# A change to a kernel

A Trainium2 kernel in Tile for eight cores. Each change is traced through the code before it is run; then its result is given, and at the end why.

## The inputs

From the reference program:

~~~python
D_MODEL = 2048
BATCH = 1
SEQ = 256
DEPTH = 2
HEAD_DIM = 128
N_HEADS = D_MODEL // HEAD_DIM
BLOCK = 128
GRID_W = 64
ROW_WIN = 8
COL_WIN = 16
A_HEADS = N_HEADS // 2
B_HEADS = N_HEADS // 2
DIFF_QK_DIM = HEAD_DIM // 2
LAMBDA_INIT = 0.2
C_HEADS = N_HEADS // 2
C_PATTERNS = ((128, 1), (512, 4), (2048, 16))
C_GROUPS = len(C_PATTERNS)
D_HEADS = N_HEADS // 2
D_KV_HEADS = D_HEADS // 4
D_HALF_WINDOW = 128
ROPE_THETA = 500000.0
ROPE_FRACTION = 4
RMS_EPS = 1e-6
NEG_INF = -1e30
EVEN_IN_WIDTHS = (
    A_HEADS * HEAD_DIM, A_HEADS * HEAD_DIM, A_HEADS * HEAD_DIM, A_HEADS * HEAD_DIM,
    B_HEADS * 2 * DIFF_QK_DIM, B_HEADS * 2 * DIFF_QK_DIM, B_HEADS * HEAD_DIM, B_HEADS * HEAD_DIM,
)
EVEN_OUT = A_HEADS * HEAD_DIM + B_HEADS * HEAD_DIM
ODD_OUT = C_HEADS * HEAD_DIM + D_HEADS * HEAD_DIM
kernel_name = "hybrid_natten_diff_dilated_swa_encoder"
_drawn_inputs = setup_float32
def setup_float32(seed: int = 0) -> dict:
    key = jax.random.key(0)
    ks = jax.random.split(key, 16)
    d = D_MODEL
    def nrm(k, shape, scale):
        return jax.random.normal(k, shape, jnp.float32) * scale
    even_in = sum(EVEN_IN_WIDTHS)
    odd_in = sum(ODD_IN_WIDTHS)
    return {
        "x": nrm(ks[0], (BATCH, SEQ, D_MODEL), 1.0),
        "l0_pre_g": 1.0 + nrm(ks[1], (d,), 0.05),
        "l0_w_in": nrm(ks[2], (d, even_in), d ** -0.5),
        "l0_rpb": nrm(ks[3], (A_HEADS, 2 * ROW_WIN - 1, 2 * COL_WIN - 1), 0.5),
        "l0_lam_q1": nrm(ks[4], (DIFF_QK_DIM,), 0.1),
        "l0_lam_k1": nrm(ks[5], (DIFF_QK_DIM,), 0.1),
        "l0_lam_q2": nrm(ks[6], (DIFF_QK_DIM,), 0.1),
        "l0_lam_k2": nrm(ks[7], (DIFF_QK_DIM,), 0.1),
        "l0_subln_g": 1.0 + nrm(ks[8], (HEAD_DIM,), 0.05),
        "l0_w_out": nrm(ks[9], (EVEN_OUT, d), EVEN_OUT ** -0.5),
        "l0_post_g": 1.0 + nrm(ks[10], (d,), 0.05),
        "l1_pre_g": 1.0 + nrm(ks[11], (d,), 0.05),
        "l1_w_in": nrm(ks[12], (d, odd_in), d ** -0.5),
        "l1_sink": nrm(ks[13], (D_HEADS,), 1.0),
        "l1_w_out": nrm(ks[14], (ODD_OUT, d), ODD_OUT ** -0.5),
        "l1_post_g": 1.0 + nrm(ks[15], (d,), 0.05),
    }
def setup_float32(seed=0):
    import zlib
    import numpy as np
    out = dict(_drawn_inputs(seed))
    spreads = {}
    factors = {'l1_sink': 8.0}
    for name, (base, spread) in spreads.items():
        noise = np.random.default_rng([zlib.crc32(name.encode()), seed]).standard_normal(out[name].shape)
        drawn = base * np.exp(spread * noise) if base else spread * noise
        out[name] = jnp.asarray(drawn.astype(out[name].dtype))
    for name, factor in factors.items():
        out[name] = (out[name] * factor).astype(out[name].dtype)
    return out
def setup_inputs():
    return {k: jnp.asarray(v).astype(jnp.bfloat16) for k, v in setup_float32(0).items()}
~~~

## The kernel

This version passes the check below. Parts that the changes do not touch are left out, as marked.

~~~python
from contextlib import ExitStack
import numpy as np
import ml_dtypes
import concourse.bass as bass
from concourse import mybir
from concourse.replica_groups import get_dma_mask_from_physical, logical_to_physical_core_id
from concourse.libnrt import PhysicalAddress
BF = mybir.dt.bfloat16
F32 = mybir.dt.float32
AF = mybir.ActivationFunctionType
ALU = mybir.AluOpType
AX = mybir.AxisListType
ALL = ("core_a", "core_b", "hbm")
COLS = ("hbm", "core_a", "core_b")
GROUPS = [list(range(8))]
EPS = 1e-6
NEG = -1e30
SC = 128.0 ** -0.5
POOL = [mybir.EngineType.Pool]
def input_shard_spec():
    return {
        "l0_rpb": (ALL, None, None),
# ... lines 23 to 35 left out
    half = rd // 2
# ... lines 37 to 52 left out
    def tiles(ok):
        return np.where(ok, 0.0, NEG).astype(np.float32).reshape(2, 128, -1).transpose(1, 0, 2).reshape(128, -1)
# ... lines 55 to 57 left out
    col = tiles((kc >= start) & (kc < start + 16))[:, :256]
# ... lines 59 to 64 left out
def _route(arm, rank):
    base = arm.logical - arm.logical % 8
    phys = logical_to_physical_core_id(base + rank, arm.node_id_4)
    to = PhysicalAddress.from_phys(phys)
    mask = get_dma_mask_from_physical(arm.pa.phys, phys)
    return dict(pid=to.pnc, routing_id=to.rid, dma_engine_mask=mask), bin(mask).count("1")
def _engines_from(arm, rank):
    base = arm.logical - arm.logical % 8
    phys = logical_to_physical_core_id(base + rank, arm.node_id_4)
    return bin(get_dma_mask_from_physical(phys, arm.pa.phys)).count("1")
def kernel(tc, ins, outs):
# ... lines 76 to 89 left out
    c1_d = nc.inline_tensor(bf(np.concatenate([cos1, sin1, mask_rest], axis=1)), name="c_one")
# ... lines 91 to 100 left out
    ):
        chain, gate_on = [], []
        sync_dep = mybir.DependencyInfo(mybir.DependencyClass.Sync, mybir.DependencyReason.DATA)
        def bulk(out_, in_, depth=4):
            d = nc.sync.dma_start(out=out_, in_=in_)
            if len(chain) >= depth:
                tc.add_manual_dep(d.ins, chain[-depth].ins.name, sync_dep, reason="few bulk loads in flight")
            while gate_on:
                tc.add_manual_dep(d.ins, gate_on.pop().ins.name, sync_dep, reason="leave the queues to the exchange")
            chain.append(d)
            return d
        xh = ap_.tile([128, 2, 1024], BF, name="xh")
# ... lines 113 to 116 left out
        ident = cp.tile([128, 128], BF, name="ident")
        nc.scalar.dma_start(out=ident[:], in_=id_d[:])
        grow = cp.tile([18, 128], BF, name="grow")
# ... lines 120 to 127 left out
        kt_v = nc.vector.snap((pid_v // 2) * 2)
# ... lines 129 to 132 left out
        REUSE = {"kc2": "kb0", "qc2": "qb0", "gd": "ka0", "gc": "qa0", "vc0": "gb0", "vc1": "vb0", "vc2": "ga0", "qc1": "va0"}
        def load_block(name, src, col, width=256, off=None, depth=4):
            t = wp.tile([128, 8, width], BF, name=name, tag=REUSE.get(name, name))
            v = src.rearrange("(k p) c -> p k c", p=128)
            for h in range(2):
                ks = slice(4 * h, 4 * h + 4)
                bulk(t[:, ks], v[:, ks, bass.ds((col_s if off is None else off) + col, width)], depth)
            blocks[name] = t
# ... lines 141 to 143 left out
        c0 = cp.tile([128, 4 * 128 + 3 * 256], BF, name="c0")
# ... lines 145 to 147 left out
        def load_wout(src, name, order):
            t = wp.tile([128, 16, 256], BF, name=name, tag="wo")
            v = src.rearrange("(k p) c -> p k c", p=128)
            for h in order:
                bulk(t[:, 4 * h:4 * h + 4], v[:, 4 * h:4 * h + 4], 2)
            return t
        wo0 = load_wout(ins["l0_w_out"], "wo0", (0, 1, 2, 3))
        c1 = cp.tile([128, 7 * 256], BF, name="c1")
        bulk(c1[:], c1_d[:], 2)
        C = 3 * 8 * 128
# ... lines 158 to 164 left out
        def load_l1(n, dep=3):
            if n in ("kd", "vd"):
                load_block(n, ins["l1_w_in"], D0 + 1024 + (256 if n == "vd" else 0), 128, kv_s, dep)
            else:
                load_block(n, ins["l1_w_in"], l1cols[n], depth=dep)
        for n in ("kd", "qd", "kc0"):
            load_l1(n, 2)
        jr, r0, r1, ones = (c0[:, i * 128:(i + 1) * 128] for i in range(4))
# ... lines 173 to 175 left out
        epsc = cp.tile([128, 1], F32, name="epsc")
        nc.vector.memset(epsc[:], EPS)
        rcv0 = [ap_.tile([128, 2, 256], BF, name="rcv0%d" % i) for i in range(4)]
        rcv1 = [ap_.tile([128, 2, 256], BF, name="rcv1%d" % i) for i in range(7)]
        ssr = ap_.tile([128, 2], F32, name="ssr")
        big = ap_.tile([128, 2, 8, 256], BF, name="big")
        mixall = [big[:, 0], big[:, 1]] + [ap_.tile([128, 8, 256], BF, name="mixall%d" % i)[:] for i in (2, 3)]
        fin = big[:].rearrange("p a b c -> p (a b c)").rearrange("p (t r f) -> p t r f", t=2, r=8)
        yall = ap_.tile([128, 2, 4, 256], BF, name="yall")
        st0 = ap_.tile([128, 8, 6], F32, name="st0")
        st1 = ap_.tile([128, 2, 8, 1], F32, name="st1")
        def mm(*a, **k):
            return nc.tensor.matmul(*a, **k)
        def tr(*a, **k):
            return nc.tensor.transpose(*a, **k)
        def rstd_of(dst, src, scale):
            nc.scalar.activation(out=dst, in_=src, func=AF.Ln, scale=scale, bias=epsc[:])
            nc.scalar.activation(out=dst, in_=dst, func=AF.Exp, scale=-0.5)
        def bcast_rows(col, name, dt=BF):
            ps = ppt.tile([128, 256], F32, name="pt")
            for t in range(2):
                dg = wk.tile([128, 128], BF, name="diag")
                nc.vector.tensor_scalar(out=dg[:], in0=ident[:], scalar1=col[:, t:t + 1], scalar2=None, op0=ALU.mult)
                mm(ps[:, t * 128:(t + 1) * 128], lhsT=ones, rhs=dg[:], start=True, stop=True)
            return ps
        def rows(col, name):
            ps = bcast_rows(col, name)
            o = ap_.tile([128, 256], BF, name=name)
            nc.vector.tensor_copy(out=o[:], in_=ps[:])
            return o
        PARITY = ("vc1", "vc2")
        SHARED = ("kd", "vd")
        def mm_block(ps, name, h, which):
            w = blocks[name]
            sl = slice(0, 128) if which is None else bass.ds(which, 128)
            if name.startswith("v"):
                for t in range(2):
                    tok = slice(t, 256, 2) if name in PARITY else slice(t * 128, (t + 1) * 128)
                    for k in range(8):
                        mm(ps[:, t * 128:(t + 1) * 128], lhsT=h[:, k, tok], rhs=w[:, k, sl], start=(k == 0), stop=(k == 7))
            else:
                for k in range(8):
                    mm(ps, lhsT=w[:, k, sl], rhs=h[:, k], start=(k == 0), stop=(k == 7))
        class Piece:
            def __init__(self, cc, sem, names, h, rcv, tag):
                self.cc, self.sem, self.names, self.h, self.rcv, self.tag = cc, sem, names, h, rcv, tag
            def other(self, j):
                if j == 0:
                    self.pso = ppj.tile([128, 2, 256], F32, name="pj")
                n = self.names[j]
                mm_block(self.pso[:, j], n, self.h, None if n in SHARED else oth_t)
                if j == 1:
                    self.snd = wk.tile([128, 2, 256], BF, name="snd", bufs=3)
                    nc.scalar.copy(out=self.snd[:], in_=self.pso[:])
            def own(self, j):
                if j == 0:
                    self.ps = ppj.tile([128, 2, 256], F32, name="pj")
                if self.names[j] not in SHARED:
                    mm_block(self.ps[:, j], self.names[j], self.h, own_t)
            def swap(self, extra=None):
                for arm in tc.SwitchCoreId(POOL, n=128):
                    route, _ = _route(arm, (arm.logical % 8) ^ 1)
                    self.cc.remote_dma(self.rcv[:], self.snd[:], remote_sem=self.sem, **route)
                    if extra:
                        self.cc.remote_dma(extra[0][:], extra[1][:], remote_sem=self.sem, **route)
                self.cc.wait_inc(self.sem, 32 if extra else 16, acquire=[self.rcv[:]] + ([extra[0][:]] if extra else []))
            def add(self, j=None):
                if not hasattr(self, "raw"):
                    self.raw = ap_.tile([128, 2, 256], BF, name="raw" + self.tag)
                if j is None and self.names[0] not in SHARED:
                    nc.vector.tensor_tensor(out=self.raw[:], in0=self.ps[:], in1=self.rcv[:], op=ALU.add)
                    return
                for i in range(2) if j is None else (j,):
                    mine = self.snd if self.names[i] in SHARED else self.ps
                    nc.vector.tensor_tensor(out=self.raw[:, i], in0=mine[:, i], in1=self.rcv[:, i], op=ALU.add)
        def rope_in(raw, cos, sin):
            c = wk.tile([128, 2, 256], BF, name="rc")
            s = wk.tile([128, 2, 256], BF, name="rs")
            bc = lambda a: a.unsqueeze(1).to_broadcast([128, 2, 256])
            nc.vector.tensor_tensor(out=s[:], in0=raw[:], in1=bc(sin), op=ALU.mult)
            nc.vector.tensor_tensor(out=c[:], in0=raw[:], in1=bc(cos), op=ALU.mult)
            return c, s
        def rope_out(cs, rot, name):
            o = ap_.tile([128, 2, 256], BF, name=name)
            p2 = ppt.tile([128, 2, 256], F32, name="pt")
            mm(p2[:], lhsT=rot, rhs=cs[1][:], start=True, stop=True)
            nc.vector.tensor_tensor(out=o[:], in0=p2[:], in1=cs[0][:], op=ALU.add)
            return o
        def gate(raw, rb, name, between=None):
            z = ap_.tile([128, 256], BF, name=name + "z")
            nc.vector.tensor_tensor(out=z[:], in0=raw, in1=rb, op=ALU.mult)
            zl = ap_.tile([128, 256], BF, name=name + "zl")
            nc.vector.tensor_scalar(out=zl[:], in0=z[:], scalar1=-85.0, scalar2=None, op0=ALU.max)
            for f in between or ():
                f()
            e = ap_.tile([128, 256], F32, name=name + "e")
            nc.scalar.activation(out=e[:], in_=zl[:], func=AF.Exp, scale=-1.0)
            nc.scalar.activation(out=e[:], in_=e[:], func=AF.Ln, bias=1.0)
            g = ap_.tile([128, 256], BF, name=name)
            nc.scalar.activation(out=g[:], in_=e[:], func=AF.Exp, scale=-1.0)
            if between is not None:
                return g, z
            gate_out((g, z))
            return g
        def gate_out(gz):
            nc.vector.tensor_tensor(out=gz[0][:], in0=gz[0][:], in1=gz[1][:], op=ALU.mult)
        def transpose_p(p, rcol, name):
            pt = ppt.tile([128, 2, 256], BF, name="pt")
            s = ap_.tile([128, 2, 256], BF, name=name)
            for kt in range(2):
                for qt in range(2):
                    tr(pt[:, kt, qt * 128:(qt + 1) * 128], p[:, qt, kt * 128:(kt + 1) * 128], ident[:])
            for kt in range(2):
                nc.vector.tensor_scalar(out=s[:, kt], in0=pt[:, kt], scalar1=rcol[:, kt:kt + 1], scalar2=None, op0=ALU.mult)
            return s
        def exp_rows(s, negm, scale, name):
            p = ap_.tile([128, 2, 256], BF, name=name)
            z = ap_.tile([128, 2], F32, name=name + "z")
            for qt in range(2):
                nc.scalar.activation(out=p[:, qt], in_=s[:, qt], func=AF.Exp, bias=negm[:, qt:qt + 1], scale=scale, accum_out=z[:, qt:qt + 1])
            return p, z
        def scale_rows(dst, p, col):
            for qt in range(2):
                nc.vector.tensor_scalar(out=dst[:, qt], in0=p[:, qt], scalar1=col[:, qt:qt + 1], scalar2=None, op0=ALU.mult)
        def share_mix(cc, sem, dst, src):
            cc.remote_dma_broadcast_einops(dst, src[:], remote_sem=sem, repeat="R p f -> S p R f")
            cc.wait_inc(sem, 16, acquire=[dst])
        ctx.enter_context(tc.manual_schedule(engines={mybir.EngineType.PE, mybir.EngineType.DVE, mybir.EngineType.Activation}))
        warm = ap_.tile([128, 512], BF, name="warm")
        nc.vector.memset(warm[:], 0.0)
        def keep_warm(n, after=None, width=512):
            rhs = warm[:] if after is None else after
            wps = ppj.tile([128, 512], F32, name="pj")
            for _ in range(n):
                mm(wps[:, 0:width], lhsT=warm[:, 0:128], rhs=rhs, start=True, stop=True)
        sq2 = ap_.tile([128, 2], F32, name="sq2")
        for t in range(2):
            ja = wk.tile([128, 1024], BF, name="ja", bufs=1)
            nc.scalar.activation(out=ja[:], in_=xh[:, t], func=AF.Square, accum_out=sq2[:, t:t + 1])
        keep_warm(8)
        h0 = ap_.tile([128, 8, 256], BF, name="h0", tag="h0")
        xT = ap_.tile([128, 8, 256], BF, name="xT")
        gcol = cp.tile([128, 18], F32, name="gcol")
        for b in range(2):
            ps = ppt.tile([128, 4, 256], BF, name="pt")
            for k in range(4):
# ... lines 322 to 324 left out
                if b == 0 and k == 0:
                    gps = ppo.tile([128, 18], BF, name="po")
# ... lines 327 to 332 left out
        with tc.collective(replica_groups=GROUPS, shared_outs=[t[:] for t in (*rcv0, ssr, big, st0, yall)], sems=11) as cc:
# ... lines 334 to 342 left out
            braw = cp.tile([128, 2, 256], BF, name="braw")
# ... lines 344 to 350 left out
            ssx = ap_.tile([128, 2], F32, name="ssx")
            nc.vector.tensor_tensor(out=ssx[:], in0=sq2[:], in1=ssr[:], op=ALU.add)
            rc0 = ap_.tile([128, 2], F32, name="rc0")
            rstd_of(rc0[:], ssx[:], 1.0 / 2048.0)
            a.swap()
            lamv = cp.tile([128, 4, 64], BF, name="lamv")
            for i, n in enumerate(("l0_lam_q1", "l0_lam_k1", "l0_lam_q2", "l0_lam_k2")):
                nc.gpsimd.dma_start(out=lamv[:, i], in_=ins[n].partition_broadcast(128))
            sub = cp.tile([128, 1], BF, name="sub")
            nc.gpsimd.dma_start(out=sub[:], in_=ins["l0_subln_g"].unsqueeze(1))
            xg = ap_.tile([128, 8, 256], BF, name="xg")
# ... lines 362 to 364 left out
            rb0 = rows(rc0, "rb0")
            cosr = ap_.tile([128, 256], BF, name="cosr")
            sinr = ap_.tile([128, 256], BF, name="sinr")
# ... lines 368 to 378 left out
            for i in range(2):
                s = pps.tile([128, 2, 256], F32, name="s")
# ... lines 381 to 385 left out
            sink = cp.tile([128, 1], BF, name="sink")
            nc.gpsimd.dma_start(out=sink[:], in_=ins["l1_sink"].partition_broadcast(128))
            gpost1 = cp.tile([128, 256], BF, name="gpost1")
            nc.gpsimd.dma_start(out=gpost1[:], in_=ins["l1_post_g"].partition_broadcast(128))
            gg = cp.tile([128, 2], F32, name="gg")
            nc.vector.tensor_tensor(out=gg[:], in0=gcol[:, 16:18], in1=gcol[:, 8:16][:, bass.ds(kt_v, 2)], op=ALU.mult)
            c.other(0)
            pb, cb = [], []
            for i in range(2):
                m = wk.tile([128, 2], F32, name="m")
# ... lines 396 to 403 left out
            kqa = ap_.tile([128, 2, 256], BF, name="kqa")
            nc.vector.tensor_tensor(out=kqa[:], in0=b.raw[:], in1=rb0[:].unsqueeze(1).to_broadcast([128, 2, 256]), op=ALU.mult)
            d.other(0)
            s = pps.tile([128, 2, 256], F32, name="s")
# ... lines 408 to 411 left out
            lp = wk.tile([128, 2, 64], F32, name="lp")
            ls = wk.tile([128, 2], F32, name="ls")
            neglam = ap_.tile([128, 1], F32, name="neglam")
# ... lines 415 to 419 left out
            sub8 = ap_.tile([128, 1], F32, name="sub8")
# ... lines 421 to 423 left out
            m = wk.tile([128, 2], F32, name="m")
# ... lines 425 to 437 left out
            ptb = transpose_p(pb[0], rc0, "ptb")
            c.add(1)
            d.own(0)
            pta = transpose_p(pa, rc0, "pta")
            po = ppo.tile([128, 256], F32, name="po")
            for kt in range(2):
                mm(po[:], lhsT=c.raw[:, 1, kt * 128:(kt + 1) * 128], rhs=ptb[:, kt], start=(kt == 0), stop=(kt == 1))
            sq = wk.tile([128, 256], BF, name="sq")
            nc.scalar.activation(out=sq[:], in_=po[:], func=AF.Square)
            c.add(0)
            ga = gate(c.raw[:, 0], rb0[:], "ga", ())
            og = wk.tile([128, 256], F32, name="og")
            nc.vector.tensor_scalar(out=og[:], in0=po[:], scalar1=sub8[:], scalar2=None, op0=ALU.mult)
            d.own(1)
            ms = ppt.tile([128, 2], F32, name="pt")
            for t in range(2):
                mm(ms[:, t:t + 1], lhsT=sq[:, t * 128:(t + 1) * 128], rhs=ones[:, 0:1], start=True, stop=True)
            rcb = wk.tile([128, 2], F32, name="rcb")
            rstd_of(rcb[:], ms[:], 1.0 / 128.0)
            d.add(0)
            gb = gate(d.raw[:, 0], rb0[:], "gb", ((lambda: d.add(1)),))
            po = ppo.tile([128, 256], F32, name="po")
# ... lines 460 to 462 left out
            mixa = ap_.tile([128, 256], BF, name="mixa")
            nc.vector.tensor_tensor(out=mixa[:], in0=po[:], in1=ga[0][:], op=ALU.mult)
            share_mix(cc, cc.sems[4], mixall[0], mixa)
            rsb = bcast_rows(rcb, "rsb")
            ogr = wk.tile([128, 256], BF, name="ogr")
            nc.vector.tensor_tensor(out=ogr[:], in0=rsb[:], in1=og[:], op=ALU.mult)
            gate_out(gb)
            mixb = ap_.tile([128, 256], BF, name="mixb")
            nc.vector.tensor_tensor(out=mixb[:], in0=ogr[:], in1=gb[0][:], op=ALU.mult)
            for t in range(2):
                ts = slice(t * 128, (t + 1) * 128)
                cc.remote_dma_broadcast_einops(mixall[1][:, :, ts], mixb[:, ts], remote_sem=cc.sems[5 + t], repeat="R p f -> S p R f")
                cc.wait_inc(cc.sems[5 + t], 16, acquire=[mixall[1][:, :, ts]])
            keep_warm(12, pta[:])
            y = [ppj.tile([128, 2, 128], F32, name="pj") for _ in range(2)]
            zg = ap_.tile([128, 2, 2, 128], BF, name="zg")
            z = ap_.tile([128, 2, 2, 128], BF, name="z")
            prod = ap_.tile([128, 2, 3, 2, 128], BF, name="prod")
            stp = ppt.tile([128, 6], F32, name="pt")
            xoT = xT[:, bass.ds(kt_v, 2)]
            col2 = lambda a: a.unsqueeze(2).to_broadcast([128, 2, 128])
            for t in range(2):
                for half in range(2):
                    for i in range(2):
                        for r in range(8):
                            mm(y[t][:, i], lhsT=wo0[:, 8 * half + r, i * 128:(i + 1) * 128], rhs=mixall[half][:, r, t * 128:(t + 1) * 128], start=(half == 0 and i == 0 and r == 0), stop=(half == 1 and i == 1 and r == 7))
            for t in range(2):
                ts = slice(t * 128, (t + 1) * 128)
                if t == 0:
                    nc.vector.tensor_tensor(out=zg[:, t], in0=y[t][:], in1=col2(gg[:]), op=ALU.mult)
                nc.vector.tensor_tensor(out=z[:, t], in0=y[t][:], in1=col2(gcol[:, 16:18]), op=ALU.mult)
                nc.scalar.activation(out=prod[:, t, 0], in_=y[t][:], func=AF.Square)
                nc.vector.tensor_tensor(out=prod[:, t, 1], in0=z[:, t], in1=xoT[:, :, ts], op=ALU.mult)
                nc.scalar.activation(out=prod[:, t, 2], in_=z[:, t], func=AF.Square)
                if t:
                    nc.vector.tensor_tensor(out=zg[:, t], in0=y[t][:], in1=col2(gg[:]), op=ALU.mult)
                if t:
                    sts = ap_.tile([128, 6], F32, name="sts")
                    for j in range(3):
                        for u in range(2):
                            for i in range(2):
                                mm(stp[:, 2 * j + u:2 * j + u + 1], lhsT=prod[:, u, j, i], rhs=ones[:, 0:1], start=(i == 0), stop=(i == 1))
                    nc.vector.tensor_copy(out=sts[:], in_=stp[:])
                    share_mix(cc, cc.sems[7], st0[:], sts)
                for arm in tc.SwitchCoreId(POOL, n=128):
                    me = arm.logical % 8
                    for peer in range(me % 2, 8, 2):
                        route, _ = _route(arm, peer)
                        cc.remote_dma(yall[:, t, me // 2], zg[:, t].rearrange("p c f -> p (c f)"), remote_sem=cc.sems[9 + t], **route)
                    total = sum(_engines_from(arm, r) for r in range(me % 2, 8, 2))
                    cc.wait_inc(cc.sems[9 + t], total, acquire=[yall[:, t]])
            keep_warm(8, prod[:, 1].rearrange("p a b c -> p (a b c)")[:, 0:512])
        st = ap_.tile([128, 6], F32, name="st")
        nc.vector.reduce_sum(out=st[:], in_=st0[:].rearrange("p r s -> p s r"), axis=AX.X)
        ry = ap_.tile([128, 2], F32, name="ry")
        rstd_of(ry[:], st[:, 0:2], 1.0 / 2048.0)
        ryp = bcast_rows(ry, "ryb")
        ryb = ap_.tile([128, 256], BF, name="ryb")
        nc.scalar.copy(out=ryb[:], in_=ryp[:])
        keep_warm(9, ryb[:], 256)
        h1 = ap_.tile([128, 8, 256], BF, name="h1", tag="h0")
        yv = yall[:].rearrange("p t r (c f) -> p (r c) t f", c=2)
        h1v = h1[:].rearrange("p k (t f) -> p k t f", t=2)
        rv = ryb[:].rearrange("p (t f) -> p t f", t=2).unsqueeze(1).to_broadcast([128, 2, 2, 128])
        for k in range(0, 8, 2):
            ht = wk.tile([128, 2, 2, 128], BF, name="ht")
            nc.vector.tensor_tensor(out=ht[:], in0=yv[:, k:k + 2], in1=rv, op=ALU.mult)
            last = nc.vector.tensor_tensor(out=h1v[:, k:k + 2], in0=ht[:], in1=xg[:, k:k + 2].rearrange("p k (t f) -> p k t f", t=2), op=ALU.add)
        gate_on.append(last)
        for n in ("qc0", "kc1", "qc1", "kc2", "qc2", "vd", "gd", "vc0", "gc", "vc1", "vc2"):
            load_l1(n)
        wo1 = load_wout(ins["l1_w_out"], "wo1", (2, 3, 0, 1))
        def masked_scores(q, k, mask):
            s = pps.tile([128, 2, 256], F32, name="s")
            for qt in range(2):
                mm(s[:, qt], lhsT=q(qt), rhs=k, start=True, stop=False)
                mm(s[:, qt], lhsT=ident[:], rhs=mask[qt], start=False, stop=True)
            return s
        mg = ap_.tile([128, 3, 2], F32, name="mg")
        zc = ap_.tile([128, 3, 2], F32, name="zc")
        pc = [None] * 3
        def dilated_scores(g, kq):
            n = 128 if g else 256
            if g:
                s = pps.tile([128, 2, 128], F32, name="s")
# ... lines 548 to 554 left out
            p = ap_.tile([128, 2, n], BF, name="pc%d" % g)
# ... lines 556 to 558 left out
        with tc.collective(replica_groups=GROUPS, shared_outs=[t[:] for t in (*rcv1, st1)] + [mixall[2], mixall[3], big[:]], sems=14) as cc:
            names = (("kd", "qd"), ("kc0", "qc0"), ("kc1", "qc1"), ("kc2", "qc2"), ("vd", "gd"), ("vc0", "gc"), ("vc1", "vc2"))
            e, f, g, h, i_, j_, k_ = [Piece(cc, cc.sems[i], n, h1, rcv1[i], "1%d" % i) for i, n in enumerate(names)]
            e.snd = wk.tile([128, 2, 256], BF, name="snd", bufs=3)
            pse = [ppj.tile([128, 256], F32, name="pj") for _ in range(3)]
# ... lines 564 to 568 left out
            ss1 = ap_.tile([128, 2], F32, name="ss1")
            nc.vector.tensor_tensor(out=ss1[:], in0=st[:, 4:6], in1=ry[:], op=ALU.mult)
            nc.vector.scalar_tensor_tensor(out=ss1[:], in0=st[:, 2:4], scalar=2.0, in1=ss1[:], op0=ALU.mult, op1=ALU.add)
# ... lines 572 to 574 left out
            rc1 = ap_.tile([128, 2], F32, name="rc1")
            rstd_of(rc1[:], ss1[:], 1.0 / 2048.0)
            e.swap()
            f.other(0)
            rb1 = rows(rc1, "rb1")
            cos1r = ap_.tile([128, 256], BF, name="cos1r")
            sin1r = ap_.tile([128, 256], BF, name="sin1r")
# ... lines 582 to 585 left out
            rpt = ppt.tile([128, 2], F32, name="pt")
            for t in range(2):
                mm(rpt[:, t:t + 1], lhsT=rb1[0:1, t::2], rhs=ones[0:1, 0:1], start=True, stop=True)
            rc1p = ap_.tile([128, 2], F32, name="rc1p")
            nc.vector.tensor_copy(out=rc1p[:], in_=rpt[:])
            f.own(1)
            e.raw = ap_.tile([128, 2, 256], BF, name="raw10")
# ... lines 593 to 601 left out
            m = wk.tile([128, 2], F32, name="m")
# ... lines 603 to 606 left out
            es = wk.tile([128, 2], F32, name="es")
# ... lines 608 to 621 left out
            psz = ppt.tile([128, 2, 256], BF, name="pt")
            for i in range(2):
                for t in range(2):
                    tr(psz[:, t, i * 128:(i + 1) * 128], z[:, t, i], ident[:])
            x1 = ap_.tile([128, 2, 256], F32, name="x1", tag="prod")
# ... lines 627 to 644 left out
            mx = wk.tile([128, 2], F32, name="mx")
            nc.vector.tensor_tensor(out=mx[:], in0=mg[:, 0], in1=mg[:, 1], op=ALU.min)
            nc.vector.tensor_tensor(out=mx[:], in0=mx[:], in1=mg[:, 2], op=ALU.min)
            cw = ap_.tile([128, 3, 2], F32, name="cw")
# ... lines 649 to 654 left out
            po = ppo.tile([128, 256], F32, name="po")
# ... lines 656 to 662 left out
            mixd = ap_.tile([128, 256], BF, name="mixd")
# ... lines 664 to 676 left out
            for n in (1, 2):
                pt = ppt.tile([128, 2, 128], BF, name="pt")
                for t in range(2):
                    tr(pt[:, t], pc[n][:, t], ident[:])
                s = ap_.tile([128, 2, 128], BF, name="ptc%d" % n)
# ... lines 682 to 685 left out
            po = ppo.tile([128, 256], F32, name="po")
# ... lines 687 to 695 left out
            mixc = ap_.tile([128, 256], BF, name="mixc")
            nc.vector.tensor_tensor(out=mixc[:], in0=po[:], in1=gc[0][:], op=ALU.mult)
            for t in range(2):
                ts = slice(t * 128, (t + 1) * 128)
                cc.remote_dma_broadcast_einops(mixall[3][:, :, ts], mixc[:, ts], remote_sem=cc.sems[8 + t], repeat="R p f -> S p R f")
                cc.wait_inc(cc.sems[8 + t], 16, acquire=[mixall[3][:, :, ts]])
            y = [ppj.tile([128, 256], F32, name="pj") for _ in range(2)]
# ... lines 703 to 705 left out
            sy = ap_.tile([128, 2], F32, name="sy")
            yg = ap_.tile([128, 2, 256], F32, name="yg")
            sy2 = ap_.tile([128, 2], F32, name="sy2")
            r2 = ap_.tile([128, 2], F32, name="r2")
            x2 = ap_.tile([128, 2, 256], BF, name="x2")
            for t in range(2):
                for r in range(8):
                    mm(y[t][:], lhsT=mixall[3][:, r, t * 128:(t + 1) * 128], rhs=wo1[:, r], start=False, stop=(r == 7))
                jc = wk.tile([128, 256], BF, name="jc")
# ... lines 715 to 717 left out
            for t in range(2):
                c1_ = slice(t, t + 1)
                nc.vector.reduce_sum(out=sy2[:, c1_], in_=st1[:, t].rearrange("p r s -> p s r"), axis=AX.X)
                rstd_of(r2[:, c1_], sy2[:, c1_], 1.0 / 2048.0)
                nc.vector.scalar_tensor_tensor(out=x2[:, t], in0=yg[:, t], scalar=r2[:, c1_], in1=x1[:, t], op0=ALU.mult, op1=ALU.add)
# ... lines 723 to 734 left out
~~~

## The check

Each version is built for the chip and then run in the instruction-level simulator with its race detector on. The run must end, and the outputs must be finite and agree with the reference within bounds. A version can fail by a data race, a semaphore race, a deadlock, NaN or inf, wrong values, a read of memory that it has not written, or a refusal by the build. The simulator fills memory that was never written with NaN and refuses most reads of bytes that still belong to an earlier tile. Tile gives a tile its slot at its first write; tiles of one tag take their slots in the order in which the code first writes them, while other ready work may be reordered; a deadlock over slots is found when the kernel is built. The race detector takes semaphore waits and drains, with what follows from them, as order. Queue order serves between TensorE's matmuls and transposes, except in the row-tile case below; on another engine it does not order a compute instruction's write after an earlier compute instruction's read, whatever the distance. It also counts as data races, when nothing orders them, two engines on one PSUM bank and 32-partition quadrant, reads included; two matmuls from different row tiles of one tiling mode into one bank and quadrant; and two Pool instructions in which different Q7 cores both read or both write the same 16 partitions, the cores being counted from each operand's start partition. A wait on an engine's compute instruction covers its earlier compute instructions. Most reads of SBUF or PSUM bytes last written under another tensor's name are refused, padding included.

## Change 1, to the kernel above

~~~diff
--- before.py
+++ after.py
@@ -149,11 +149,11 @@
             t = wp.tile([128, 16, 256], BF, name=name, tag="wo")
             v = src.rearrange("(k p) c -> p k c", p=128)
             for h in order:
-                bulk(t[:, 4 * h:4 * h + 4], v[:, 4 * h:4 * h + 4], 2)
+                bulk(t[:, 4 * h:4 * h + 4], v[:, 4 * h:4 * h + 4], 3)
             return t
         wo0 = load_wout(ins["l0_w_out"], "wo0", (0, 1, 2, 3))
         c1 = cp.tile([128, 7 * 256], BF, name="c1")
-        bulk(c1[:], c1_d[:], 2)
+        bulk(c1[:], c1_d[:], 3)
         C = 3 * 8 * 128
         D0 = 3 * C + 1024
         kv_s = nc.sync.snap((pid_s // 4) * 128)
@@ -167,8 +167,8 @@
                 load_block(n, ins["l1_w_in"], D0 + 1024 + (256 if n == "vd" else 0), 128, kv_s, dep)
             else:
                 load_block(n, ins["l1_w_in"], l1cols[n], depth=dep)
-        for n in ("kd", "qd", "kc0"):
-            load_l1(n, 2)
+        for n in ("kd", "qd"):
+            load_l1(n, 3)
         jr, r0, r1, ones = (c0[:, i * 128:(i + 1) * 128] for i in range(4))
         cos0t, sin0t, maska = (c0[:, 512 + i * 256:512 + (i + 1) * 256] for i in range(3))
         cos1t, sin1t, maskn0, maskn1, maskd0, maskd1 = (c1[:, i * 256:(i + 1) * 256] for i in range(6))
@@ -181,25 +181,30 @@
         big = ap_.tile([128, 2, 8, 256], BF, name="big")
         mixall = [big[:, 0], big[:, 1]] + [ap_.tile([128, 8, 256], BF, name="mixall%d" % i)[:] for i in (2, 3)]
         fin = big[:].rearrange("p a b c -> p (a b c)").rearrange("p (t r f) -> p t r f", t=2, r=8)
-        yall = ap_.tile([128, 2, 4, 256], BF, name="yall")
+        yall = ap_.tile([128, 4, 2, 256], BF, name="yall")
         st0 = ap_.tile([128, 8, 6], F32, name="st0")
         st1 = ap_.tile([128, 2, 8, 1], F32, name="st1")
         def mm(*a, **k):
             return nc.tensor.matmul(*a, **k)
         def tr(*a, **k):
             return nc.tensor.transpose(*a, **k)
-        def rstd_of(dst, src, scale):
-            nc.scalar.activation(out=dst, in_=src, func=AF.Ln, scale=scale, bias=epsc[:])
-            nc.scalar.activation(out=dst, in_=dst, func=AF.Exp, scale=-0.5)
-        def bcast_rows(col, name, dt=BF):
+        def rstd_of(src, scale, name, f32=True, bf16=True, n=2):
+            l = ap_.tile([128, n], F32, name=name + "l")
+            nc.scalar.activation(out=l[:], in_=src, func=AF.Ln, scale=scale, bias=epsc[:])
+            res = []
+            for want, dt in ((bf16, BF), (f32, F32)):
+                if want:
+                    o = ap_.tile([128, n], dt, name=name + ("b" if dt == BF else "f"))
+                    nc.scalar.activation(out=o[:], in_=l[:], func=AF.Exp, scale=-0.5)
+                    res.append(o)
+            return res[::-1] if len(res) == 2 else res[0]
+        def bcast_rows(colb):
             ps = ppt.tile([128, 256], F32, name="pt")
             for t in range(2):
-                dg = wk.tile([128, 128], BF, name="diag")
-                nc.vector.tensor_scalar(out=dg[:], in0=ident[:], scalar1=col[:, t:t + 1], scalar2=None, op0=ALU.mult)
-                mm(ps[:, t * 128:(t + 1) * 128], lhsT=ones, rhs=dg[:], start=True, stop=True)
+                mm(ps[:, t * 128:(t + 1) * 128], lhsT=colb[:, t:t + 1].to_broadcast([128, 128]), rhs=ident[:], start=True, stop=True)
             return ps
-        def rows(col, name):
-            ps = bcast_rows(col, name)
+        def rows(colb, name):
+            ps = bcast_rows(colb)
             o = ap_.tile([128, 256], BF, name=name)
             nc.vector.tensor_copy(out=o[:], in_=ps[:])
             return o
@@ -268,25 +273,28 @@
             nc.vector.tensor_scalar(out=zl[:], in0=z[:], scalar1=-85.0, scalar2=None, op0=ALU.max)
             for f in between or ():
                 f()
-            e = ap_.tile([128, 256], F32, name=name + "e")
+            g = (ap_.tile([128, 256], BF, name=name), z, zl, ap_.tile([128, 256], F32, name=name + "e"))
+            if between is not False:
+                gate_act(g)
+            return g
+        def gate_act(g):
+            g, z, zl, e = g
             nc.scalar.activation(out=e[:], in_=zl[:], func=AF.Exp, scale=-1.0)
             nc.scalar.activation(out=e[:], in_=e[:], func=AF.Ln, bias=1.0)
-            g = ap_.tile([128, 256], BF, name=name)
             nc.scalar.activation(out=g[:], in_=e[:], func=AF.Exp, scale=-1.0)
-            if between is not None:
-                return g, z
-            gate_out((g, z))
-            return g
         def gate_out(gz):
             nc.vector.tensor_tensor(out=gz[0][:], in0=gz[0][:], in1=gz[1][:], op=ALU.mult)
-        def transpose_p(p, rcol, name):
+        def transpose_p(p, rcol, name, act=False):
             pt = ppt.tile([128, 2, 256], BF, name="pt")
             s = ap_.tile([128, 2, 256], BF, name=name)
             for kt in range(2):
                 for qt in range(2):
                     tr(pt[:, kt, qt * 128:(qt + 1) * 128], p[:, qt, kt * 128:(kt + 1) * 128], ident[:])
             for kt in range(2):
-                nc.vector.tensor_scalar(out=s[:, kt], in0=pt[:, kt], scalar1=rcol[:, kt:kt + 1], scalar2=None, op0=ALU.mult)
+                if act:
+                    nc.scalar.mul(out=s[:, kt], in_=pt[:, kt], mul=rcol[:, kt:kt + 1])
+                else:
+                    nc.vector.tensor_scalar(out=s[:, kt], in0=pt[:, kt], scalar1=rcol[:, kt:kt + 1], scalar2=None, op0=ALU.mult)
             return s
         def exp_rows(s, negm, scale, name):
             p = ap_.tile([128, 2, 256], BF, name=name)
@@ -301,6 +309,11 @@
             cc.remote_dma_broadcast_einops(dst, src[:], remote_sem=sem, repeat="R p f -> S p R f")
             cc.wait_inc(sem, 16, acquire=[dst])
         ctx.enter_context(tc.manual_schedule(engines={mybir.EngineType.PE, mybir.EngineType.DVE, mybir.EngineType.Activation}))
+        def share_halves(cc, sems, dst, src):
+            for t in range(2):
+                ts = slice(t * 128, (t + 1) * 128)
+                cc.remote_dma_broadcast_einops(dst[:, :, ts], src[:, ts], remote_sem=sems[t], repeat="R p f -> S p R f")
+                cc.wait_inc(sems[t], 16, acquire=[dst[:, :, ts]])
         warm = ap_.tile([128, 512], BF, name="warm")
         nc.vector.memset(warm[:], 0.0)
         def keep_warm(n, after=None, width=512):
@@ -330,7 +343,7 @@
                 ks = slice(4 * b + 2 * c, 4 * b + 2 * c + 2)
                 nc.vector.tensor_tensor(out=h0[:, ks], in0=ps[:, 2 * c:2 * c + 2], in1=gcol[:, ks].unsqueeze(2).to_broadcast([128, 2, 256]), op=ALU.mult)
             nc.scalar.copy(out=xT[:, 4 * b:4 * b + 4], in_=ps[:])
-        with tc.collective(replica_groups=GROUPS, shared_outs=[t[:] for t in (*rcv0, ssr, big, st0, yall)], sems=11) as cc:
+        with tc.collective(replica_groups=GROUPS, shared_outs=[t[:] for t in (*rcv0, ssr, big, st0, yall)], sems=12) as cc:
             pieces = [Piece(cc, cc.sems[i], n, h0, rcv0[i], "0%d" % i) for i, n in enumerate((("kb0", "qb0"), ("ka0", "qa0"), ("ga0", "vb0"), ("gb0", "va0")))]
             a, b, c, d = pieces
             a.other(0)
@@ -350,8 +363,7 @@
             a.own(1)
             ssx = ap_.tile([128, 2], F32, name="ssx")
             nc.vector.tensor_tensor(out=ssx[:], in0=sq2[:], in1=ssr[:], op=ALU.add)
-            rc0 = ap_.tile([128, 2], F32, name="rc0")
-            rstd_of(rc0[:], ssx[:], 1.0 / 2048.0)
+            rc0, rc0b = rstd_of(ssx[:], 1.0 / 2048.0, "rc0")
             a.swap()
             lamv = cp.tile([128, 4, 64], BF, name="lamv")
             for i, n in enumerate(("l0_lam_q1", "l0_lam_k1", "l0_lam_q2", "l0_lam_k2")):
@@ -362,7 +374,7 @@
             for k in range(4):
                 nc.scalar.mul(out=xg[:, k], in_=xT[:, k], mul=gcol[:, 8 + k:9 + k])
             b.other(0)
-            rb0 = rows(rc0, "rb0")
+            rb0 = rows(rc0b, "rb0")
             cosr = ap_.tile([128, 256], BF, name="cosr")
             sinr = ap_.tile([128, 256], BF, name="sinr")
             nc.vector.tensor_tensor(out=sinr[:], in0=sin0t, in1=rb0[:], op=ALU.mult)
@@ -388,6 +400,10 @@
             gpost1 = cp.tile([128, 256], BF, name="gpost1")
             nc.gpsimd.dma_start(out=gpost1[:], in_=ins["l1_post_g"].partition_broadcast(128))
             gg = cp.tile([128, 2], F32, name="gg")
+            gst = cp.tile([128, 2, 3], BF, name="gst")
+            nc.vector.memset(gst[:], 1.0)
+            nc.vector.tensor_tensor(out=gst[:, :, 1], in0=gcol[:, 16:18], in1=gcol[:, 16:18], op=ALU.mult)
+            nc.vector.tensor_copy(out=gst[:, :, 2], in_=gcol[:, 16:18])
             nc.vector.tensor_tensor(out=gg[:], in0=gcol[:, 16:18], in1=gcol[:, 8:16][:, bass.ds(kt_v, 2)], op=ALU.mult)
             c.other(0)
             pb, cb = [], []
@@ -435,25 +451,25 @@
             c.own(1)
             nc.vector.reciprocal(out=za[:], in_=za[:])
             scale_rows(pa, pa, za)
-            ptb = transpose_p(pb[0], rc0, "ptb")
+            ptb = transpose_p(pb[0], rc0, "ptb", act=True)
             c.add(1)
+            c.add(0)
+            ga = gate(c.raw[:, 0], rb0[:], "ga", False)
             d.own(0)
-            pta = transpose_p(pa, rc0, "pta")
+            pta = transpose_p(pa, rc0, "pta", act=True)
             po = ppo.tile([128, 256], F32, name="po")
             for kt in range(2):
                 mm(po[:], lhsT=c.raw[:, 1, kt * 128:(kt + 1) * 128], rhs=ptb[:, kt], start=(kt == 0), stop=(kt == 1))
             sq = wk.tile([128, 256], BF, name="sq")
             nc.scalar.activation(out=sq[:], in_=po[:], func=AF.Square)
-            c.add(0)
-            ga = gate(c.raw[:, 0], rb0[:], "ga", ())
+            gate_act(ga)
             og = wk.tile([128, 256], F32, name="og")
             nc.vector.tensor_scalar(out=og[:], in0=po[:], scalar1=sub8[:], scalar2=None, op0=ALU.mult)
             d.own(1)
             ms = ppt.tile([128, 2], F32, name="pt")
             for t in range(2):
                 mm(ms[:, t:t + 1], lhsT=sq[:, t * 128:(t + 1) * 128], rhs=ones[:, 0:1], start=True, stop=True)
-            rcb = wk.tile([128, 2], F32, name="rcb")
-            rstd_of(rcb[:], ms[:], 1.0 / 128.0)
+            rcb = rstd_of(ms[:], 1.0 / 128.0, "rcb", f32=False)
             d.add(0)
             gb = gate(d.raw[:, 0], rb0[:], "gb", ((lambda: d.add(1)),))
             po = ppo.tile([128, 256], F32, name="po")
@@ -462,74 +478,73 @@
             gate_out(ga)
             mixa = ap_.tile([128, 256], BF, name="mixa")
             nc.vector.tensor_tensor(out=mixa[:], in0=po[:], in1=ga[0][:], op=ALU.mult)
-            share_mix(cc, cc.sems[4], mixall[0], mixa)
-            rsb = bcast_rows(rcb, "rsb")
+            share_halves(cc, (cc.sems[4], cc.sems[11]), mixall[0], mixa)
+            rsb = bcast_rows(rcb)
             ogr = wk.tile([128, 256], BF, name="ogr")
             nc.vector.tensor_tensor(out=ogr[:], in0=rsb[:], in1=og[:], op=ALU.mult)
             gate_out(gb)
             mixb = ap_.tile([128, 256], BF, name="mixb")
             nc.vector.tensor_tensor(out=mixb[:], in0=ogr[:], in1=gb[0][:], op=ALU.mult)
-            for t in range(2):
-                ts = slice(t * 128, (t + 1) * 128)
-                cc.remote_dma_broadcast_einops(mixall[1][:, :, ts], mixb[:, ts], remote_sem=cc.sems[5 + t], repeat="R p f -> S p R f")
-                cc.wait_inc(cc.sems[5 + t], 16, acquire=[mixall[1][:, :, ts]])
+            share_halves(cc, cc.sems[5:7], mixall[1], mixb)
             keep_warm(12, pta[:])
-            y = [ppj.tile([128, 2, 128], F32, name="pj") for _ in range(2)]
-            zg = ap_.tile([128, 2, 2, 128], BF, name="zg")
-            z = ap_.tile([128, 2, 2, 128], BF, name="z")
-            prod = ap_.tile([128, 2, 3, 2, 128], BF, name="prod")
-            stp = ppt.tile([128, 6], F32, name="pt")
-            xoT = xT[:, bass.ds(kt_v, 2)]
-            col2 = lambda a: a.unsqueeze(2).to_broadcast([128, 2, 128])
-            for t in range(2):
-                for half in range(2):
+            y = [[p.tile([128, 128], F32, name=n) for _ in range(2)] for p, n in ((ppj, "pj"), (pps, "s"))]
+            zg = ap_.tile([128, 2, 256], BF, name="zg")
+            z = ap_.tile([128, 2, 256], BF, name="z")
+            prod = ap_.tile([128, 2, 2, 256], BF, name="prod")
+            stp = ppt.tile([128, 2, 3], F32, name="pt")
+            sts = ap_.tile([128, 6], F32, name="sts")
+            for half in range(2):
+                for t in range(2):
                     for i in range(2):
                         for r in range(8):
-                            mm(y[t][:, i], lhsT=wo0[:, 8 * half + r, i * 128:(i + 1) * 128], rhs=mixall[half][:, r, t * 128:(t + 1) * 128], start=(half == 0 and i == 0 and r == 0), stop=(half == 1 and i == 1 and r == 7))
+                            mm(y[t][i][:], lhsT=wo0[:, 8 * half + r, i * 128:(i + 1) * 128], rhs=mixall[half][:, r, t * 128:(t + 1) * 128], start=(half == 0 and r == 0), stop=(half == 1 and r == 7))
             for t in range(2):
                 ts = slice(t * 128, (t + 1) * 128)
-                if t == 0:
-                    nc.vector.tensor_tensor(out=zg[:, t], in0=y[t][:], in1=col2(gg[:]), op=ALU.mult)
-                nc.vector.tensor_tensor(out=z[:, t], in0=y[t][:], in1=col2(gcol[:, 16:18]), op=ALU.mult)
-                nc.scalar.activation(out=prod[:, t, 0], in_=y[t][:], func=AF.Square)
-                nc.vector.tensor_tensor(out=prod[:, t, 1], in0=z[:, t], in1=xoT[:, :, ts], op=ALU.mult)
-                nc.scalar.activation(out=prod[:, t, 2], in_=z[:, t], func=AF.Square)
+                for i in range(2):
+                    nc.scalar.activation(out=prod[:, 0, i, ts], in_=y[t][i][:], func=AF.Square)
+                    if t == 0:
+                        nc.vector.tensor_scalar(out=zg[:, i, ts], in0=y[t][i][:], scalar1=gg[:, i:i + 1], scalar2=None, op0=ALU.mult)
+                for i in range(2):
+                    nc.vector.tensor_tensor(out=prod[:, 1, i, ts], in0=y[t][i][:], in1=xT[:, bass.ds(kt_v + i, 1), ts].squeeze(1), op=ALU.mult)
                 if t:
-                    nc.vector.tensor_tensor(out=zg[:, t], in0=y[t][:], in1=col2(gg[:]), op=ALU.mult)
-                if t:
-                    sts = ap_.tile([128, 6], F32, name="sts")
-                    for j in range(3):
-                        for u in range(2):
-                            for i in range(2):
-                                mm(stp[:, 2 * j + u:2 * j + u + 1], lhsT=prod[:, u, j, i], rhs=ones[:, 0:1], start=(i == 0), stop=(i == 1))
-                    nc.vector.tensor_copy(out=sts[:], in_=stp[:])
+                    keep_warm(2, pta[:])
+                    for u in range(2):
+                        us = slice(u * 128, (u + 1) * 128)
+                        for i in range(2):
+                            mm(stp[:, u, 0:2], lhsT=prod[:, 0, i, us], rhs=gst[:, i, 0:2], start=(i == 0), stop=(i == 1))
+                        for i in range(2):
+                            mm(stp[:, u, 2:3], lhsT=prod[:, 1, i, us], rhs=gst[:, i, 2:3], start=(i == 0), stop=(i == 1))
+                    nc.vector.tensor_copy(out=sts[:], in_=stp[:].rearrange("p t s -> p (t s)"))
                     share_mix(cc, cc.sems[7], st0[:], sts)
+                    for i in range(2):
+                        nc.vector.tensor_scalar(out=zg[:, i, ts], in0=y[t][i][:], scalar1=gg[:, i:i + 1], scalar2=None, op0=ALU.mult)
                 for arm in tc.SwitchCoreId(POOL, n=128):
                     me = arm.logical % 8
                     for peer in range(me % 2, 8, 2):
                         route, _ = _route(arm, peer)
-                        cc.remote_dma(yall[:, t, me // 2], zg[:, t].rearrange("p c f -> p (c f)"), remote_sem=cc.sems[9 + t], **route)
+                        cc.remote_dma(yall[:, me // 2, :, ts], zg[:, :, ts], remote_sem=cc.sems[9 + t], **route)
                     total = sum(_engines_from(arm, r) for r in range(me % 2, 8, 2))
-                    cc.wait_inc(cc.sems[9 + t], total, acquire=[yall[:, t]])
-            keep_warm(8, prod[:, 1].rearrange("p a b c -> p (a b c)")[:, 0:512])
+                    cc.wait_inc(cc.sems[9 + t], total, acquire=[yall[:, :, :, ts]])
+            for t in range(2):
+                for i in range(2):
+                    nc.scalar.mul(out=z[:, i, t * 128:(t + 1) * 128], in_=y[t][i][:], mul=gcol[:, 16 + i:17 + i])
+            keep_warm(7, prod[:, 1].rearrange("p c t -> p (c t)"))
         st = ap_.tile([128, 6], F32, name="st")
         nc.vector.reduce_sum(out=st[:], in_=st0[:].rearrange("p r s -> p s r"), axis=AX.X)
-        ry = ap_.tile([128, 2], F32, name="ry")
-        rstd_of(ry[:], st[:, 0:2], 1.0 / 2048.0)
-        ryp = bcast_rows(ry, "ryb")
+        ry, ryh = rstd_of(st[:].rearrange("p (t s) -> p s t", t=2)[:, 0], 1.0 / 2048.0, "ry")
+        ryp = bcast_rows(ryh)
         ryb = ap_.tile([128, 256], BF, name="ryb")
         nc.scalar.copy(out=ryb[:], in_=ryp[:])
-        keep_warm(9, ryb[:], 256)
+        keep_warm(4, prod[:, 1].rearrange("p c t -> p (c t)"))
         h1 = ap_.tile([128, 8, 256], BF, name="h1", tag="h0")
-        yv = yall[:].rearrange("p t r (c f) -> p (r c) t f", c=2)
-        h1v = h1[:].rearrange("p k (t f) -> p k t f", t=2)
-        rv = ryb[:].rearrange("p (t f) -> p t f", t=2).unsqueeze(1).to_broadcast([128, 2, 2, 128])
+        yv = yall[:].rearrange("p r c t -> p (r c) t")
+        rv = ryb[:].unsqueeze(1).to_broadcast([128, 2, 256])
         for k in range(0, 8, 2):
-            ht = wk.tile([128, 2, 2, 128], BF, name="ht")
+            ht = wk.tile([128, 2, 256], BF, name="ht")
             nc.vector.tensor_tensor(out=ht[:], in0=yv[:, k:k + 2], in1=rv, op=ALU.mult)
-            last = nc.vector.tensor_tensor(out=h1v[:, k:k + 2], in0=ht[:], in1=xg[:, k:k + 2].rearrange("p k (t f) -> p k t f", t=2), op=ALU.add)
+            last = nc.vector.tensor_tensor(out=h1[:, k:k + 2], in0=ht[:], in1=xg[:, k:k + 2], op=ALU.add)
         gate_on.append(last)
-        for n in ("qc0", "kc1", "qc1", "kc2", "qc2", "vd", "gd", "vc0", "gc", "vc1", "vc2"):
+        for n in ("kc0", "qc0", "kc1", "qc1", "kc2", "qc2", "vd", "gd", "vc0", "gc", "vc1", "vc2"):
             load_l1(n)
         wo1 = load_wout(ins["l1_w_out"], "wo1", (2, 3, 0, 1))
         def masked_scores(q, k, mask):
@@ -567,16 +582,15 @@
             for j in range(2):
                 nc.scalar.copy(out=e.snd[:, j], in_=pse[j][:])
             ss1 = ap_.tile([128, 2], F32, name="ss1")
-            nc.vector.tensor_tensor(out=ss1[:], in0=st[:, 4:6], in1=ry[:], op=ALU.mult)
-            nc.vector.scalar_tensor_tensor(out=ss1[:], in0=st[:, 2:4], scalar=2.0, in1=ss1[:], op0=ALU.mult, op1=ALU.add)
+            nc.vector.tensor_tensor(out=ss1[:], in0=st[:, 1::3], in1=ry[:], op=ALU.mult)
+            nc.vector.scalar_tensor_tensor(out=ss1[:], in0=st[:, 2::3], scalar=2.0, in1=ss1[:], op0=ALU.mult, op1=ALU.add)
             nc.vector.tensor_tensor(out=ss1[:], in0=ss1[:], in1=ry[:], op=ALU.mult)
             nc.vector.tensor_tensor(out=ss1[:], in0=ss1[:], in1=ssx[:], op=ALU.add)
             nc.vector.tensor_scalar(out=ss1[:], in0=ss1[:], scalar1=0.0, scalar2=None, op0=ALU.max)
-            rc1 = ap_.tile([128, 2], F32, name="rc1")
-            rstd_of(rc1[:], ss1[:], 1.0 / 2048.0)
+            rc1, rc1b = rstd_of(ss1[:], 1.0 / 2048.0, "rc1")
             e.swap()
             f.other(0)
-            rb1 = rows(rc1, "rb1")
+            rb1 = rows(rc1b, "rb1")
             cos1r = ap_.tile([128, 256], BF, name="cos1r")
             sin1r = ap_.tile([128, 256], BF, name="sin1r")
             nc.vector.tensor_tensor(out=sin1r[:], in0=sin1t, in1=rb1[:], op=ALU.mult)
@@ -622,7 +636,7 @@
             psz = ppt.tile([128, 2, 256], BF, name="pt")
             for i in range(2):
                 for t in range(2):
-                    tr(psz[:, t, i * 128:(i + 1) * 128], z[:, t, i], ident[:])
+                    tr(psz[:, t, i * 128:(i + 1) * 128], z[:, i, t * 128:(t + 1) * 128], ident[:])
             x1 = ap_.tile([128, 2, 256], F32, name="x1", tag="prod")
             for t in range(2):
                 nc.vector.scalar_tensor_tensor(out=x1[:, t], in0=psz[:, t], scalar=ry[:, t:t + 1], in1=xh[:, t, bass.ds(xc_v, 256)], op0=ALU.mult, op1=ALU.add)
@@ -695,10 +709,7 @@
                     mm(pov[:, t], lhsT=k_.raw[:, n, t * 128:(t + 1) * 128], rhs=ptc[n][:, t], start=False, stop=(n == 1 and t == 1))
             mixc = ap_.tile([128, 256], BF, name="mixc")
             nc.vector.tensor_tensor(out=mixc[:], in0=po[:], in1=gc[0][:], op=ALU.mult)
-            for t in range(2):
-                ts = slice(t * 128, (t + 1) * 128)
-                cc.remote_dma_broadcast_einops(mixall[3][:, :, ts], mixc[:, ts], remote_sem=cc.sems[8 + t], repeat="R p f -> S p R f")
-                cc.wait_inc(cc.sems[8 + t], 16, acquire=[mixall[3][:, :, ts]])
+            share_halves(cc, cc.sems[8:10], mixall[3], mixc)
             y = [ppj.tile([128, 256], F32, name="pj") for _ in range(2)]
             for t in range(2):
                 for r in range(8):
@@ -706,7 +717,6 @@
             sy = ap_.tile([128, 2], F32, name="sy")
             yg = ap_.tile([128, 2, 256], F32, name="yg")
             sy2 = ap_.tile([128, 2], F32, name="sy2")
-            r2 = ap_.tile([128, 2], F32, name="r2")
             x2 = ap_.tile([128, 2, 256], BF, name="x2")
             for t in range(2):
                 for r in range(8):
@@ -718,8 +728,8 @@
             for t in range(2):
                 c1_ = slice(t, t + 1)
                 nc.vector.reduce_sum(out=sy2[:, c1_], in_=st1[:, t].rearrange("p r s -> p s r"), axis=AX.X)
-                rstd_of(r2[:, c1_], sy2[:, c1_], 1.0 / 2048.0)
-                nc.vector.scalar_tensor_tensor(out=x2[:, t], in0=yg[:, t], scalar=r2[:, c1_], in1=x1[:, t], op0=ALU.mult, op1=ALU.add)
+                r2 = rstd_of(sy2[:, c1_], 1.0 / 2048.0, "r2%d" % t, bf16=False, n=1)
+                nc.vector.scalar_tensor_tensor(out=x2[:, t], in0=yg[:, t], scalar=r2[:], in1=x1[:, t], op0=ALU.mult, op1=ALU.add)
                 for arm in tc.SwitchCoreId(POOL, n=128):
                     me = arm.logical % 8
                     route, _ = _route(arm, 0)
~~~

### Trace

1. The diff, hunk by hunk.
 - `load_wout`, the `c1` load and `kd`/`qd` go to depth 3. `kc0` leaves the early loads and joins the list after `gate_on`.
 - `yall` becomes `[128, 4, 2, 256]`.
 - `rstd_of` now allocates its outputs, and `bcast_rows` uses a broadcast `lhsT` with no `diag` tile.
 - `gate` splits into `gate` and `gate_act`. `transpose_p` gains `act`. `share_halves` is new.
 - `sems` goes from 11 to 12, and `sems[11]` is used for the second half of `mixall[0]`.
 - `gst` is new (`cp`, BF, `[128, 2, 3]`).
 - `c.add(0)` and the first part of gate `ga` move ahead of `d.own(0)`.
 - `y` becomes four PSUM tiles (two `pj`, two `s`). `zg`, `z`, `prod` and `stp` are relaid, statistics come from `gst`, and `z` moves to ACT after the sends.
 - `st` is indexed with stride 3, `h1` uses flat views, `z` transposes are re-indexed, and `r2` is allocated per `t`.

2. Loads. Does a gate on `kc0` close a cycle? `gate_on.append(last)` holds the final DVE write of `h1`. The first `bulk` after it is now half 0 of `kc0`, which waits for that write. `h1` needs `yall`, `ryb` and `xg`, none of which needs `kc0`. The visible consumer is `f`, whose `f.other(0)` follows `e.swap()`. `kc0` is absent from `REUSE`, so it has its own tag and waits on no old block. With depth 3, `chain[-3]` exists whenever `len(chain) >= 3`. No cycle.

3. `rstd_of`. The loop runs BF first, then F32, so `res` is `[b, f]` and `res[::-1]` gives `[f, b]`. This matches `rc0, rc0b`, `ry, ryh` and `rc1, rc1b`. `rcb` takes only BF, and `r2` only F32 with `n=1`, shape `[128, 1]`, used whole as `scalar=r2[:]`. Each result is written by ACT before any reader.

4. `bcast_rows`. `colb[:, t:t + 1].to_broadcast([128, 128])` is stationary with column step 0, and `ident` moves. Out[m, n] = sum over p of col[p]·I[p, n] = col[n], the same row broadcast as before. Both operands are BF. The Trainium skill gives the fast weight load a column step range from -1,023 to 1,024 (TensorE: Matmul & The Clock Gate), which includes 0. The second `start=True` clears bits in the bank and leaves the first 128 columns' data.

5. `gate`. With `between=False`, `for f in between or ()` runs nothing, `gate_act` is skipped, and the tuple `(g, z, zl, e)` is returned. `gate_act(ga)` then fills `g` before `gate_out(ga)`, which uses elements 0 and 1. `gb` passes a tuple of one function, so `gate_act` runs inside. A call with the default `None` would now skip `gate_out` and return a tuple. The printed layer-1 use `gc[0][:]` already expects a tuple. The call for `gd` is among the lines left out, so nothing is decided there.

6. Order around `c.add(0)`. It reads `c.ps[:, 0]`, `c.rcv[:, 0]` and writes `c.raw[:, 0]`. `c.add(1)`, just before it, needs the same swap wait, which acquires all of `rcv`. `d.own(0)` follows on PE. ACT now does the scaling of `ptb` and `pta`; it waits for PE transposes, which wait for DVE-scaled `pb`/`pa`, and no DVE step before them needs these ACT results. `nc.scalar.mul` with a `[128, 1]` pointer and PSUM input is a legal ScalarE read. No loop.

7. `share_halves`. `sems[4]` counts 16 for half 0 and `sems[11]` 16 for half 1. Indices 0 to 3 are pieces, 5 and 6 `mixb`, 7 `st0`, 9 and 10 `yall`; 11 is new within `sems=12`. Each sem therefore keeps one stream. Layer 1 uses `sems[8:10]`, the same indices as the removed loop.

8. `y` slots. Can four tiles live at once? `y[0][*]` takes two `pj`, `y[1][*]` two `s`. The pool lines are left out. `pse` in layer 1 already takes three `pj` tiles, with copies of `pse[0]` and `pse[1]` coming afterwards. The first-layer loop creates two `s` tiles before a separate loop begins their row maxima, which points to at least two `s` slots. If `keep_warm(2, pta[:])` had to wait for a `y[0]` slot, would it deadlock? The release needs ACT's `z` for `y[0]`; ACT reaches it after Squares that need only earlier PE matmuls. The DVE `zg` reads for t=0 also precede. It would be a wait, not a cycle.

9. `y` accumulation. Half 0, t=0, i=0: r=0 starts, r=1..7 add. The other three tiles do the same. Half 1, r=0 has `start=False` and adds; r=7 stops. Does one `start` wipe another group? The Trainium skill says `first_mm` clears the whole bank in the quadrants written (PSUM — Partial Sum Buffer), but each tile is padded to its own bank, so interleaved groups stay intact. ACT Square and DVE reads of one `y` bank are pairs that Tile serialises.

10. Statistics. `gst` is memset to 1, then column 1 = g², column 2 = g, so every element is written before the matmuls. For u=0: `stp[:, 0, 0:2]` receives y² against (1, g²), finishing at i=1; `stp[:, 0, 2:3]` then starts and clears only bits of the finished columns. u=1 repeats. The order is (Σy², Σz², Σzx) per token tile. `st` view `p s t` at s=0 picks 0 and 3; `1::3` picks 1 and 4 = Σz²; `2::3` picks 2 and 5 = Σzx. `ss1` = (Σz²·ry + 2Σzx)·ry + ssx, as before. BF rounding of g² is of the same size as the BF products already used.

11. `xT[:, bass.ds(kt_v + i, 1), ts].squeeze(1)`: `kt_v` is at most 6, so the index reaches 7 of 8. One input is PSUM, the other SBUF, shape `[128, 128]`.

12. Exchange. Source `zg[:, :, ts]` and destination `yall[:, me // 2, :, ts]` are both `[128, 2, 128]`. Engine masks and `total` are unchanged, and the outer dimension stays 128. The t=1 `zg` write touches columns 128..255, disjoint from t=0's DMA source. Both waits together acquire all of `yall` before `h1`. `p r c t -> p (r c) t` has steps 512 and 256, so k = 2r + c as before.

13. `z` and `prod`. ACT writes `z[:, i, t block]` before the transposes, which read the same block. `prod` is 2·2·256·2 = 2048 bytes, and `x1` with tag `prod` is 2·256·4 = 2048. The PE warm-up reads of `prod[:, 1]` precede `x1`, which waits for the slot. Removed `xoT` and `col2` have no remaining printed use.

14. Weighing: no fault follows from the printed lines. The riskiest new access is the pair of live `s` tiles for `y[1]`; the two `s` tiles of the first-layer score loop support it. The hidden call for `gd` is a residual risk. The forecast is a pass.

Verdict before the run: it passes the check (chance of passing: 77 in 100).

### Result

The version was refused by the build.

~~~text
AssertionError: expected contiguous dims after the partition dim: ap=[[512, 128], [256, 2], [1, 128]]
~~~

## Trying a fix

The build demands contiguous dims after the partition dim and prints `[[512, 128], [256, 2], [1, 128]]`. A row step of 512 is the relaid `zg`, `[128, 2, 256]`. The slice `zg[:, :, ts]` takes 128 of each 256 columns, so its two runs start 256 apart. `cc.remote_dma` refuses that source; step 12 compared only shapes. The destination `yall[:, me // 2, :, ts]` has the same gap, with row step 2048. Before the change, `zg[:, t]` and `yall[:, t, me // 2]` were each 256 adjacent elements. With `cc.remote_dma` kept between these tiles, a repair must supply one contiguous run per partition at both ends. Putting `t` outermost in both tiles does so for both halves, with the sends and `total` unchanged; sending each `i` separately would double both. Only the first operation for `h1` then needs a split view.

~~~diff
--- before.py
+++ after.py
@@ -182,5 +182,5 @@
         mixall = [big[:, 0], big[:, 1]] + [ap_.tile([128, 8, 256], BF, name="mixall%d" % i)[:] for i in (2, 3)]
         fin = big[:].rearrange("p a b c -> p (a b c)").rearrange("p (t r f) -> p t r f", t=2, r=8)
-        yall = ap_.tile([128, 4, 2, 256], BF, name="yall")
+        yall = ap_.tile([128, 2, 4, 256], BF, name="yall")
         st0 = ap_.tile([128, 8, 6], F32, name="st0")
         st1 = ap_.tile([128, 2, 8, 1], F32, name="st1")
@@ -489,5 +489,5 @@
             keep_warm(12, pta[:])
             y = [[p.tile([128, 128], F32, name=n) for _ in range(2)] for p, n in ((ppj, "pj"), (pps, "s"))]
-            zg = ap_.tile([128, 2, 256], BF, name="zg")
+            zg = ap_.tile([128, 2, 2, 128], BF, name="zg")
             z = ap_.tile([128, 2, 256], BF, name="z")
             prod = ap_.tile([128, 2, 2, 256], BF, name="prod")
@@ -504,5 +504,5 @@
                     nc.scalar.activation(out=prod[:, 0, i, ts], in_=y[t][i][:], func=AF.Square)
                     if t == 0:
-                        nc.vector.tensor_scalar(out=zg[:, i, ts], in0=y[t][i][:], scalar1=gg[:, i:i + 1], scalar2=None, op0=ALU.mult)
+                        nc.vector.tensor_scalar(out=zg[:, t, i], in0=y[t][i][:], scalar1=gg[:, i:i + 1], scalar2=None, op0=ALU.mult)
                 for i in range(2):
                     nc.vector.tensor_tensor(out=prod[:, 1, i, ts], in0=y[t][i][:], in1=xT[:, bass.ds(kt_v + i, 1), ts].squeeze(1), op=ALU.mult)
@@ -518,12 +518,12 @@
                     share_mix(cc, cc.sems[7], st0[:], sts)
                     for i in range(2):
-                        nc.vector.tensor_scalar(out=zg[:, i, ts], in0=y[t][i][:], scalar1=gg[:, i:i + 1], scalar2=None, op0=ALU.mult)
+                        nc.vector.tensor_scalar(out=zg[:, t, i], in0=y[t][i][:], scalar1=gg[:, i:i + 1], scalar2=None, op0=ALU.mult)
                 for arm in tc.SwitchCoreId(POOL, n=128):
                     me = arm.logical % 8
                     for peer in range(me % 2, 8, 2):
                         route, _ = _route(arm, peer)
-                        cc.remote_dma(yall[:, me // 2, :, ts], zg[:, :, ts], remote_sem=cc.sems[9 + t], **route)
+                        cc.remote_dma(yall[:, t, me // 2], zg[:, t].rearrange("p c f -> p (c f)"), remote_sem=cc.sems[9 + t], **route)
                     total = sum(_engines_from(arm, r) for r in range(me % 2, 8, 2))
-                    cc.wait_inc(cc.sems[9 + t], total, acquire=[yall[:, :, :, ts]])
+                    cc.wait_inc(cc.sems[9 + t], total, acquire=[yall[:, t]])
             for t in range(2):
                 for i in range(2):
@@ -538,9 +538,9 @@
         keep_warm(4, prod[:, 1].rearrange("p c t -> p (c t)"))
         h1 = ap_.tile([128, 8, 256], BF, name="h1", tag="h0")
-        yv = yall[:].rearrange("p r c t -> p (r c) t")
-        rv = ryb[:].unsqueeze(1).to_broadcast([128, 2, 256])
+        yv = yall[:].rearrange("p t r (c f) -> p (r c) t f", c=2)
+        rv = ryb[:].rearrange("p (t f) -> p t f", t=2).unsqueeze(1).to_broadcast([128, 2, 2, 128])
         for k in range(0, 8, 2):
             ht = wk.tile([128, 2, 256], BF, name="ht")
-            nc.vector.tensor_tensor(out=ht[:], in0=yv[:, k:k + 2], in1=rv, op=ALU.mult)
+            nc.vector.tensor_tensor(out=ht[:].rearrange("p k (t f) -> p k t f", t=2), in0=yv[:, k:k + 2], in1=rv, op=ALU.mult)
             last = nc.vector.tensor_tensor(out=h1[:, k:k + 2], in0=ht[:], in1=xg[:, k:k + 2], op=ALU.add)
         gate_on.append(last)
~~~

Each send now moves 256 adjacent elements per partition between the same kinds of slices as the passing kernel, and each wait acquires one contiguous `yall[:, t]`. Tile sizes and counts stay. In the `h1` view, k = 2r + c has step 128 and `t` step 1024, which matches the senders' layout. The refusal stopped the build before later lines, so the `gst` statistics, the slots of `y` and the left-out gate call for `gd` remain untested; they are the main risk. Chance of passing: 80 in 100.

The patched version passed the check.

The run confirms the contiguity repair and that the rest of the change passes with it, including the `y` slots and the left-out `gd` gate; it was not run on a chip. The patch cures the fault and gives up the layout in which the 256 tokens of a channel are adjacent in `yall` and `zg`. No run isolated the destination's rule. "step 12 compared only shapes" is too narrow: it also named the engine masks, `total` and the outer dimension.

## Why change 1 failed

The deciding rule is the build's, and comes from the message: the refused operand of `cc.remote_dma` must have contiguous dims after the partition dim. Whether the destination, split in the same way, would also be refused was not run. Before the change, `t` stood ahead of the channel dims in `zg` and `yall`, so each half of the tokens was one run in both operands.

On a chip. The build refuses this version, so no program exists and nothing reaches a chip.

The trace in hindsight. Step 12 went wrong. It wrote "Source `zg[:, :, ts]` and destination `yall[:, me // 2, :, ts]` are both `[128, 2, 128]`" and took matching shapes, unchanged engine masks and the outer dimension as enough. It did not write out the strides of the two sliced operands.

The removed line pointed at the risk: it sent `zg[:, t].rearrange("p c f -> p (c f)")` into `yall[:, t, me // 2]`, flat on both sides, and `swap` sends whole tiles. The strided `mixall[1][:, :, ts]` passes as a destination of another call, `remote_dma_broadcast_einops`, whose source `mixb[:, ts]` is one run, so it vouched for nothing here.

Step 8 also leaned on a "separate loop" of row maxima as evidence for two `s` slots; the printed lines do not show those maxima. The patched version keeps the same four `y` tiles and passes, so that risk did not fail the check. Step 14, with the strides of step 12 unchecked, ranked the wrong access as riskiest and forecast a pass.

To carry over. When a change relays a buffer sent by `remote_dma`, write out the step and count of each dim after the partition for the source and the destination, and compare them with the flat operands that the call had before; equal shapes are not enough.
